# A change to a kernel

A Trainium2 kernel in Tile for eight cores. Each change is traced through the code before it is run; then its result is given, and at the end why.

## The inputs

From the reference program:

~~~python
D_MODEL = 1024
BATCH = 1
SEQ = 2048
DEPTH = 2
MEM_LEN = 256
MIX_W = D_MODEL
GROUP_W = MIX_W // 4
N_FOX_HEADS = 4
N_SB_HEADS = 4
N_MLA_HEADS = 4
N_MEM_HEADS = 4
HEAD_DIM = GROUP_W // 4
MLA_Q_RANK = 256
MLA_KV_RANK = 128
MLA_NOPE = HEAD_DIM
MLA_ROPE = 32
MLA_V = GROUP_W // N_MLA_HEADS
ROPE_THETA = 10000.0
BLOCK_Q = 128
LN_EPS = 1e-5
RMS_EPS = 1e-6
FOX_FORGET_BIAS_INIT = 3.0
DEEPNORM_ALPHA = (2 * DEPTH) ** 0.25
DEEPNORM_BETA = (8 * DEPTH) ** -0.25
SPLIT_SIZES = (GROUP_W, GROUP_W, GROUP_W, N_FOX_HEADS,
               GROUP_W, GROUP_W, GROUP_W,
               MLA_Q_RANK, MLA_KV_RANK, MLA_ROPE,
               GROUP_W,
               MIX_W)
IN_COLS = sum(SPLIT_SIZES)
kernel_name = 'hybrid_fox_stickbreak_mla_memory_deepnorm'
_drawn_inputs = setup_float32
def setup_float32(seed: int = 0) -> dict:
    key = jax.random.key(0)
    ks = jax.random.split(key, 18)
    f32 = jnp.float32
    nrm = lambda k, shape: jax.random.normal(k, shape, f32)
    return {
        'x': nrm(ks[0], (BATCH, SEQ, D_MODEL)),
        'mem': nrm(ks[1], (BATCH, MEM_LEN, D_MODEL)),
        'ln_in_g': 1.0 + 0.02 * nrm(ks[2], (D_MODEL,)),
        'ln_in_b': 0.02 * nrm(ks[3], (D_MODEL,)),
        'mem_ln_g': 1.0 + 0.02 * nrm(ks[4], (D_MODEL,)),
        'mem_ln_b': 0.02 * nrm(ks[5], (D_MODEL,)),
        'w_in': nrm(ks[6], (DEPTH, D_MODEL, IN_COLS)) * D_MODEL ** -0.5,
        'b_forget': FOX_FORGET_BIAS_INIT + 0.1 * nrm(ks[7], (DEPTH, N_FOX_HEADS)),
        'mla_q_norm_g': 1.0 + 0.02 * nrm(ks[8], (DEPTH, MLA_Q_RANK)),
        'w_mla_q_up': nrm(ks[9], (DEPTH, MLA_Q_RANK, N_MLA_HEADS * (MLA_NOPE + MLA_ROPE))) * MLA_Q_RANK ** -0.5,
        'mla_kv_norm_g': 1.0 + 0.02 * nrm(ks[10], (DEPTH, MLA_KV_RANK)),
        'w_mla_kv_up': nrm(ks[11], (DEPTH, MLA_KV_RANK, N_MLA_HEADS * (MLA_NOPE + MLA_V))) * MLA_KV_RANK ** -0.5,
        'w_mem_kv': nrm(ks[12], (DEPTH, D_MODEL, 2 * GROUP_W)) * D_MODEL ** -0.5,
        'w_out': nrm(ks[13], (DEPTH, MIX_W, D_MODEL)) * (MIX_W ** -0.5 * DEEPNORM_BETA),
        'ln_g': 1.0 + 0.02 * nrm(ks[14], (DEPTH, D_MODEL)),
        'ln_b': 0.02 * nrm(ks[15], (DEPTH, D_MODEL)),
    }
def setup_float32(seed=0):
    import zlib
    import numpy as np
    out = dict(_drawn_inputs(seed))
    spreads = {}
    factors = {'mem': 3.798,
     'ln_in_g': 2.77,
     'ln_in_b': 2.906,
     'mem_ln_g': 8.0,
     'mem_ln_b': 8.0,
     'b_forget': 64.0,
     'mla_q_norm_g': 8.0,
     'w_mla_q_up': 3.846,
     'mla_kv_norm_g': 8.0,
     'w_mla_kv_up': 3.198,
     'w_mem_kv': 3.494}
    for name, (base, spread) in spreads.items():
        noise = np.random.default_rng([zlib.crc32(name.encode()), seed]).standard_normal(out[name].shape)
        drawn = base * np.exp(spread * noise) if base else spread * noise
        out[name] = __import__('jax').numpy.asarray(drawn.astype(out[name].dtype))
    for name, factor in factors.items():
        out[name] = (out[name] * factor).astype(out[name].dtype)
    return out
def setup_inputs():
    return {k: jnp.asarray(v).astype(jnp.bfloat16) for k, v in setup_float32(0).items()}
~~~

## The kernel

This version passes the check below. Parts that the changes do not touch are left out, as marked.

~~~python
import numpy as np
from concourse import bass, mybir
F32 = mybir.dt.float32
F16 = mybir.dt.float16
BF = mybir.dt.bfloat16
AF = mybir.ActivationFunctionType
ALU = mybir.AluOpType
AX = mybir.AxisListType
GROUPS = [list(range(8))]
NEG = -1.0e30
ALPHA = 4 ** 0.25
MLA_SCALE = 96 ** -0.5
# ... lines 13 to 15 left out
def _tables():
    p = np.arange(128)
    R, m = p // 16, p % 16
    key = 8 * m + R
    tneg = np.where(key[:, None] >= key[None, :], -1.0, 0.0).astype(np.float16)
# ... lines 21 to 27 stand in the diff
        for s in range(2):
            for i in range(2):
                k = 8 * (m + 16 * i) + R
# ... lines 31 to 36 stand in the diff
    for c in range(8):
        pos = (8 * np.arange(256) + c).astype(np.float32)
        ang = (pos[None, :] * inv[:, None]).astype(np.float32)
        co, si = np.cos(ang), np.sin(ang)
        cs[c, 0] = np.tile(np.concatenate([co, co], 0), (4, 1))
        cs[c, 1] = np.tile(np.concatenate([-si, si], 0), (4, 1))
# ... lines 43 to 49 stand in the diff
    tneg_np, tri_np, m2_np, mt_np, cs_np = _tables()
    import ml_dtypes
    d_tneg = nc.inline_tensor(tneg_np, name="c_tneg")
    d_tri = nc.inline_tensor(tri_np, name="c_tri")
    d_m2 = nc.inline_tensor(m2_np, name="c_mtwo")
    d_mt = nc.inline_tensor(mt_np, name="c_mt")
    d_cs = nc.inline_tensor(cs_np, name="c_cs")
    eye = np.eye(128, dtype=np.float32)
    d_i32 = nc.inline_tensor(eye, name="c_eyef")
    d_i16 = nc.inline_tensor(eye.astype(np.float16), name="c_eyeh")
    d_ibf = nc.inline_tensor(eye.astype(ml_dtypes.bfloat16), name="c_eyeb")
    pid = nc.partition_id()
# ... lines 62 to 68 stand in the diff
        psp = es.enter_context(tc.psum_pool(name="psp", bufs=4))
        def ps_tile(dt=F32, n=512):
            return psp.tile([128, n], dt, tag="ps", name="ps")
        def big_tile():
            return big.tile([128, 1024], F32, tag="big", name="bigt")
        i32 = cp.tile([128, 128], F32, name="i32")
        i16 = cp.tile([128, 128], F16, name="i16")
        ibf = cp.tile([128, 128], BF, name="ibf")
        tneg = cp.tile([128, 128], F16, name="tneg")
        nones = cp.tile([128, 128], F16, name="nones")
# ... lines 79 to 95 stand in the diff
            src = ins[name_dram] if l is None else ins[name_dram][l]
            nc.scalar.dma_start(out=t[:, 0:n], in_=src.rearrange("(k p) -> p k", p=128), )
            f = cp.tile([128, 8], F32, name="lf_" + name_dram + str(l))
            nc.vector.tensor_copy(out=f[:, 0:n], in_=t[:, 0:n])
            return f
# ... lines 101 to 127 stand in the diff
        VM = pp.tile([128, 16, 260], F16, name="VM")
# ... lines 129 to 146 stand in the diff
                return PT[:, 0:2048].rearrange("p (t w) -> p t w", t=8)[:, 2 * j:2 * j + 2, 32 * j:256]
            return PT[:, 2048:3072].rearrange("p (t w) -> p t w", t=8)[:, 2 * j - 8:2 * j - 6, 32 * j - 128:128]
        def pt_blk(PT, t, b):
            if t < 8:
                return PT[:, t * 256 + b * 128:t * 256 + b * 128 + 128]
            return PT[:, 2048 + (t - 8) * 128:2048 + (t - 7) * 128]
        def next_pt():
# ... lines 154 to 192 stand in the diff
                ps = ps_tile()
                for b in range(2):
                    nc.tensor.transpose(out=ps[:, b * 128:(b + 1) * 128], in_=n[:, b, kt * 128:(kt + 1) * 128], identity=i32[:])
                nc.scalar.activation(out=hi[:, kt, :], in_=ps[:, 0:256], func=AF.Identity, bias=bb[:, kt:kt + 1], scale=g[:, kt:kt + 1])
                if lo is not None:
                    tmp = tp.tile([128, 256], F32, name="thl", bufs=1)
                    nc.vector.tensor_scalar(out=tmp[:], in0=ps[:, 0:256], scalar1=g[:, kt:kt + 1], scalar2=bb[:, kt:kt + 1], op0=ALU.mult, op1=ALU.add)
                    nc.vector.tensor_tensor(out=lo[:, kt, :], in0=tmp[:], in1=hi[:, kt, :], op=ALU.subtract)
        def projT(ps_ap, wv, c0, hs):
            n = 8 * len(hs)
            i = 0
            for hT in hs:
                for kt in range(8):
                    nc.tensor.matmul(ps_ap, lhsT=wv[:, kt, c0:c0 + 128], rhs=hT[:, kt, :], start=(i == 0), stop=(i == n - 1))
                    i += 1
        def projR(ps_ap, wv, n, hs, b):
            k = 8 * len(hs)
            i = 0
            for hT in hs:
                for kt in range(8):
                    nc.tensor.matmul(ps_ap, lhsT=hT[:, kt, b * 128:(b + 1) * 128], rhs=wv[:, kt, 0:n], start=(i == 0), stop=(i == k - 1))
                    i += 1
        def v4(ap, e=65):
            return ap.rearrange("p (h e) -> p h e", e=e)
# ... lines 217 to 220 left out
        def split_heads(ps, hi, lo, hp, scale, perm=False):
            for e in range(2):
                h = 2 * hp + e
                if perm:
                    nc.scalar.mul(out=aperm(hi[0:64, h, :]), in_=tperm(ps[64 * e:64 * e + 64, 0:256]), mul=scale)
                else:
                    nc.scalar.mul(out=hi[0:64, h, :], in_=ps[64 * e:64 * e + 64, 0:256], mul=scale)
            if lo is not None:
                hu = tp.tile([128, 256], F16, name="hu", bufs=1)
                nc.scalar.mul(out=hu[:], in_=ps[:, 0:256], mul=scale)
                lu = tp.tile([128, 256], F16, name="lu", bufs=1)
                nc.vector.scalar_tensor_tensor(out=lu[:], in0=ps[:, 0:256], scalar=scale, in1=hu[:], op0=ALU.mult, op1=ALU.subtract)
                for e in range(2):
                    nc.vector.tensor_copy(out=lo[0:64, 2 * hp + e, :], in_=lu[64 * e:64 * e + 64, :])
        def max_causal(h, Q, K, rows, mx):
            m1 = tp.tile([128, 1], F32, name="m1")
            for (qb, kb) in ((0, 0), (1, 0), (1, 1)):
                bt = big_tile()
                for c in range(2):
                    nc.tensor.matmul(bt[:, c * 512:(c + 1) * 512].rearrange("p (r t) -> p r t", t=8), lhsT=Q[0:rows, h, qb * 128:(qb + 1) * 128],
                                     rhs=K[0:rows, h, 1024 * c:1024 * c + 1024].rearrange("p (r t) -> p r t", t=16)[:, :, 8 * kb:8 * kb + 8], start=True, stop=True)
                if qb == 1 and kb == 0:
                    nc.vector.tensor_reduce(out=m1[:], in_=bt[:], axis=AX.X, op=ALU.max)
# ... lines 244 to 256 stand in the diff
                ps = ps_tile()
                pv = ps[:, 0:2 * W].rearrange("p (i w) -> p i w", i=2)
                nc.tensor.matmul(pv[:, :, 0:32], lhsT=ibf[:], rhs=mt[:, msk, :].rearrange("p (i w) -> p i w", i=2), start=True, stop=False, skip_group_check=True)
# ... lines 260 to 273 left out
        def pv_causal(h, PT, V):
            ps = ps_tile()
            for b in range(2):
                nt = 8 * (b + 1)
                for t in range(nt):
                    nc.tensor.matmul(ps[:, b * 128:b * 128 + 65], lhsT=pt_blk(PT, t, b), rhs=V[:, t, h * 65:(h + 1) * 65],
                                     start=(t == 0), stop=(t == nt - 1))
            return ps
        def gate_out(ps, col, mix, sg, norm=True):
            if norm:
                rz = tp.tile([128, 2], F32, name="rz")
# ... lines 285 to 291 stand in the diff
            offs.append(o)
            o += 256 - 32 * (t // 2)
        TOT = o
# ... lines 295 to 325 stand in the diff
            wKF = wslot(l, LCOLS["fk"], 256)
            wckv = wp.tile([128, 2080], BF, tag="w", name="w")
# ... lines 328 to 338 left out
            for s in range(2):
                for k in range(2):
                    dst = wqr[:, s, k, :].rearrange("p (h e) -> p h e", h=4)
                    src = wqu[:, k, 0:384].rearrange("p (h e) -> p h e", h=4)
                    if s == 0:
                        nc.gpsimd.tensor_copy(out=dst, in_=src[:, :, 64:96])
                    else:
                        nc.gpsimd.tensor_copy(out=dst[:, :, 0:16], in_=src[:, :, 80:96])
# ... lines 347 to 359 stand in the diff
                def bcast_v(sem, Vall, Vmine, acq, f=260):
                    for b in range(2):
                        bcast(sem, Vall[:, 8 * b:8 * b + 8, :], Vmine[:, b, :], "R (t m) f -> S (R m) t f", acq, sizes=dict(m=16))
# ... lines 363 to 372 left out
                for hp in range(2):
                    ps = ps_tile()
                    projT(ps[:, 0:256], wKF, hp * 128, hi_only)
                    split_heads(ps, KFm, None, hp, 1.0, perm=True)
                bcast(0, KF[0:64], KFm[0:64], "R p h f -> S p h R f", KF[0:64])
# ... lines 378 to 384 stand in the diff
                rr = tp.tile([128, 256], F32, name="rr", bufs=1)
                nc.vector.tensor_scalar(out=rr[:], in0=ps2[:, 0:256], scalar1=1.0 / 128, scalar2=1e-6, op0=ALU.mult, op1=ALU.add)
# ... lines 387 to 392 left out
                if split:
                    nc.vector.tensor_tensor(out=ckh[:, 1, :], in0=cn[:], in1=ckh[:, 0, :], op=ALU.subtract)
                ns = 2 if split else 1
                KMm = tp.tile([128, 2, 4, 256], F16, name="KMm", bufs=1)
# ... lines 397 to 403 stand in the diff
                for h in range(4):
                    nc.gpsimd.tensor_copy(out=aperm(KMm[64:96, 0, h, :]), in_=tperm(r1[64:96, :]))
                if split:
# ... lines 407 to 416 left out
                for b in range(2):
                    ps = ps_tile()
# ... lines 419 to 427 stand in the diff
                    ps = ps_tile()
                    projT(ps[:, 0:256], wKS, hp * 128, hi_only)
                    nc.scalar.copy(out=aperm(KSm[:, hp, :]), in_=tperm(ps[:, 0:256]))
                for b in range(2):
                    ps = ps_tile()
                    projR(ps[:, 0:256], wVS, 256, hi_only, b)
# ... lines 434 to 446 stand in the diff
                projT(ps[:, 0:256], wMQ, hp * 128, hs)
                split_heads(ps, QE, QEL if split else None, hp, 0.125)
            wQF = wslot(l, LCOLS["fq"], 256)
            for hp in range(2):
                ps = ps_tile()
                projT(ps[:, 0:256], wQF, hp * 128, hi_only)
# ... lines 453 to 459 stand in the diff
            ps2 = ps_tile()
            for k in range(2):
                nc.tensor.matmul(ps2[:, 0:256], lhsT=ones32[:], rhs=cs2[:, k, :], start=(k == 0), stop=(k == 1))
# ... lines 463 to 467 left out
            for k in range(2):
                cn = tp.tile([128, 256], F32, name="cn", bufs=1)
                nc.vector.scalar_tensor_tensor(out=cn[:], in0=psc[:, k * 512:k * 512 + 256], scalar=gq[l][:, k:k + 1], in1=rr[:], op0=ALU.mult, op1=ALU.mult)
# ... lines 471 to 477 stand in the diff
                    for k in range(2):
                        nc.tensor.matmul(ps_ap, lhsT=wap(k), rhs=cqh[:, s, k, :], start=(i == 0), stop=(i == 2 * ns - 1))
# ... lines 480 to 486 left out
            psu = ps_tile()
            qup(psu[:, 0:256], lambda k: wqr[:, 0, k, :])
# ... lines 489 to 495 stand in the diff
            hu = tp.tile([128, 256], F16, name="hu", bufs=1)
            nc.scalar.copy(out=hu[:], in_=r1[:])
# ... lines 498 to 505 left out
            for hp in range(2):
                ps = ps_tile()
# ... lines 508 to 545 stand in the diff
                for b in range(2):
                    for kt in range(2):
# ... lines 548 to 560 left out
            Fh = tp.tile([128, 2, 64], F16, name="Fh")
            nc.vector.tensor_scalar(out=Fh[:, 0, :], in0=Ft[:], scalar1=1.0 / 64, scalar2=None, op0=ALU.mult)
# ... lines 563 to 580 stand in the diff
                    tm.append((lambda t: KMf[0:96, h, t::16], QML[0:96, h, :]))
# ... lines 582 to 598 stand in the diff
                    if t == 14:
# ... lines 600 to 616 stand in the diff
                v = t[:, 0:2048].rearrange("p (k n) -> p k n", k=2)
                nc.sync.dma_start(out=v, in_=ins["w_out"][l, i * 256:(i + 1) * 256, :].rearrange("(k p) c -> p k c", p=128))
# ... lines 619 to 625 left out
            for b in range(2):
                bt = big_tile()
# ... lines 628 to 633 left out
            if l == 0:
                transpose_hl(n0, hT, None, g1, b1)
# ... lines 636 to 654 stand in the diff
~~~

## The check

Each version is built for the chip and then run in the instruction-level simulator with its race detector on. The run must end, and the outputs must be finite and agree with the reference within bounds. A version can fail by a data race, a semaphore race, a deadlock, NaN or inf, wrong values, a read of memory that it has not written, or a refusal by the build. The simulator fills memory that was never written with NaN and refuses most reads of bytes that still belong to an earlier tile. Tile gives a tile its slot at its first write; tiles of one tag take their slots in the order in which the code first writes them, while other ready work may be reordered; a deadlock over slots is found when the kernel is built. The race detector takes semaphore waits and drains, with what follows from them, as order. Queue order serves between TensorE's matmuls and transposes, except in the row-tile case below; on another engine it does not order a compute instruction's write after an earlier compute instruction's read, whatever the distance. It also counts as data races, when nothing orders them, two engines on one PSUM bank and 32-partition quadrant, reads included; two matmuls from different row tiles of one tiling mode into one bank and quadrant; and two Pool instructions in which different Q7 cores both read or both write the same 16 partitions, the cores being counted from each operand's start partition. A wait on an engine's compute instruction covers its earlier compute instructions. Most reads of SBUF or PSUM bytes last written under another tensor's name are refused, padding included.

## Change 1, to the kernel above

~~~diff
--- before.py
+++ after.py
@@ -21,7 +21,7 @@
     tri = np.where(key[:, None] <= key[None, :], 1.0, 0.0).astype(np.float32)
     mq = np.arange(128)
     m2 = np.zeros((8, 128, 8, 128), np.float32)
-    mt = np.zeros((8, 2, 128, 2, 32), np.float32)
+    mt = np.zeros((8, 3, 128, 2, 32), np.float32)
     for c in range(8):
         vis = (8 * np.arange(128)[None, None, :] + np.arange(8)[None, :, None]) <= (8 * mq[:, None, None] + c)
         m2[c] = np.where(vis, 0.0, NEG)
@@ -31,6 +31,8 @@
                 q = 8 * np.arange(32) + c
                 v = (k[:, None] <= q[None, :]) if s == 0 else (k[:, None] < q[None, :])
                 mt[c, s, :, i, :] = np.where(v, 0.0, NEG)
+                if s == 1:
+                    mt[c, 2, :, i, :] = v
     half = 16
     inv = (np.float32(10000.0) ** (-np.arange(half, dtype=np.float32) / np.float32(half))).astype(np.float32)
     cs = np.zeros((8, 2, 128, 256), np.float32)
@@ -43,7 +45,7 @@
     import ml_dtypes
     bf = ml_dtypes.bfloat16
     m2 = m2.reshape(8, 128, 8, 8, 16).transpose(0, 1, 2, 4, 3)
-    return tneg, tri, m2.reshape(8, 128, 1024).astype(bf), mt.reshape(8, 2, 128, 64).astype(bf), cs
+    return tneg, tri, m2.reshape(8, 128, 1024).astype(bf), mt.reshape(8, 3, 128, 64).astype(bf), cs
 def kernel(tc, ins, outs):
     nc = tc.nc
     out = outs[0]
@@ -62,7 +64,7 @@
     from contextlib import ExitStack
     with ExitStack() as es:
         cp = es.enter_context(tc.sbuf_pool(name="consts", bufs=1))
-        wp = es.enter_context(tc.sbuf_pool(name="weights", bufs=5))
+        wp = es.enter_context(tc.sbuf_pool(name="weights", bufs=6))
         pp = es.enter_context(tc.sbuf_pool(name="persist", bufs=1))
         tp = es.enter_context(tc.sbuf_pool(name="temps", bufs=2))
         big = es.enter_context(tc.psum_pool(name="big", bufs=2))
@@ -79,17 +81,17 @@
         tri = cp.tile([128, 128], F32, name="tri")
         ones32 = cp.tile([128, 128], F32, name="ones32")
         m2 = cp.tile([128, 1024], BF, name="m2")
-        mt = cp.tile([128, 2, 64], BF, name="mt")
+        mt = cp.tile([128, 3, 64], BF, name="mt")
         cosr = cp.tile([128, 256], F32, name="cosr")
         sinr = cp.tile([128, 256], F32, name="sinr")
         powe = cp.tile([128, 2], F32, name="powe")
         ones16c = cp.tile([128, 16], F32, name="ones16c")
+        d_row = nc.inline_tensor(np.full((1, 8192), 64.0, np.float16), name="c_row")
         xt = tp.tile([128, 2, 1024], BF, tag="fourA", name="xt", bufs=1)
-        memx = tp.tile([128, 2, 1024], BF, tag="fourB", name="memx", bufs=1)
+        memx = tp.tile([32, 1024], BF, tag="QL", name="memx", bufs=1)
         xv = ins["x"].rearrange("b (m c) d -> b c m d", c=8)
         for b in range(2):
             nc.sync.dma_start(out=xt[:, b, :], in_=xv[0, bass.ds(pid, 1), b * 128:(b + 1) * 128, :].rearrange("o p d -> (o p) d"))
-        nc.scalar.dma_start(out=memx[:], in_=ins["mem"][0].rearrange("(b p) d -> p b d", p=128))
         nc.scalar.dma_start(out=i32[:], in_=d_i32[:, :])
         def load_cols(name_dram, l, n=8):
             t = cp.tile([128, 8], BF, name="lc_" + name_dram + str(l))
@@ -101,27 +103,33 @@
         with nc.allow_non_contiguous_dma(reason="small vectors"):
             gin = load_cols("ln_in_g", None)
             bin_ = load_cols("ln_in_b", None)
-            gmem = load_cols("mem_ln_g", None)
-            bmem = load_cols("mem_ln_b", None)
-            g1 = load_cols("ln_g", 0)
-            b1 = load_cols("ln_b", 0)
-            gq = [load_cols("mla_q_norm_g", l, 2) for l in range(2)]
-            gkv = [load_cols("mla_kv_norm_g", l, 1) for l in range(2)]
-        for dst, src in ((i16, d_i16), (ibf, d_ibf), (tneg, d_tneg), (tri, d_tri)):
-            nc.scalar.dma_start(out=dst[:], in_=src[:, :])
-        nc.sync.dma_start(out=m2[:], in_=d_m2[bass.ds(pid, 1), :, :].rearrange("o p d -> (o p) d"))
-        nc.sync.dma_start(out=mt[:], in_=d_mt[bass.ds(pid, 1), :, :, :].rearrange("o s p d -> (o p) s d"))
-        nc.sync.dma_start(out=cosr[:], in_=d_cs[bass.ds(pid, 1), 0, :, :].rearrange("o p d -> (o p) d"))
-        nc.sync.dma_start(out=sinr[:], in_=d_cs[bass.ds(pid, 1), 1, :, :].rearrange("o p d -> (o p) d"))
+        nc.vector.memset(powe[:], -0.5)
+        nc.vector.memset(ones32[:], 1.0)
         nc.vector.memset(nones[:], -1.0)
-        nc.vector.memset(ones32[:], 1.0)
-        nc.vector.memset(powe[:], -0.5)
         nc.vector.memset(ones16c[:], 1.0)
+        memv = ins["mem"][0].rearrange("(k r i) d -> r k i d", k=2, r=8)
+        for k in range(2):
+            nc.sync.dma_start(out=memx[16 * k:16 * k + 16, :], in_=memv[bass.ds(pid, 1), k, :, :].rearrange("o i d -> (o i) d"))
         bfor = cp.tile([128, 2, 4], BF, name="bfor")
         for l in range(2):
             nc.scalar.dma_start(out=bfor[:, l, :], in_=ins["b_forget"][l:l + 1, :].to_broadcast([128, 4]))
+        def late_consts():
+            nonlocal gmem, bmem, g1, b1, gq, gkv
+            with nc.allow_non_contiguous_dma(reason="small vectors"):
+                gkv = [load_cols("mla_kv_norm_g", l, 1) for l in range(2)]
+                gmem = load_cols("mem_ln_g", None)
+                bmem = load_cols("mem_ln_b", None)
+                gq = [load_cols("mla_q_norm_g", l, 2) for l in range(2)]
+                g1 = load_cols("ln_g", 0)
+                b1 = load_cols("ln_b", 0)
+            nc.scalar.dma_start(out=cosr[:], in_=d_cs[bass.ds(pid, 1), 0, :, :].rearrange("o p d -> (o p) d"))
+            nc.scalar.dma_start(out=sinr[:], in_=d_cs[bass.ds(pid, 1), 1, :, :].rearrange("o p d -> (o p) d"))
+            for dst, src in ((i16, d_i16), (ibf, d_ibf), (tneg, d_tneg), (tri, d_tri)):
+                nc.scalar.dma_start(out=dst[:], in_=src[:, :])
+            nc.scalar.dma_start(out=m2[:], in_=d_m2[bass.ds(pid, 1), :, :].rearrange("o p d -> (o p) d"))
+            nc.scalar.dma_start(out=mt[:], in_=d_mt[bass.ds(pid, 1), :, :, :].rearrange("o s p d -> (o p) s d"))
+        gmem = bmem = g1 = b1 = gq = gkv = None
         KF = pp.tile([128, 4, 8, 256], F16, name="KF")
-        KM = pp.tile([128, 4, 8, 256], F16, name="KM")
         KS = pp.tile([128, 2, 8, 256], F16, name="KS")
         VF = pp.tile([128, 16, 260], F16, name="VF")
         VS = pp.tile([128, 16, 260], F16, name="VS")
@@ -129,18 +137,17 @@
         QF = pp.tile([128, 4, 256], F16, name="QF")
         QM = pp.tile([128, 4, 256], F16, name="QM")
         QE = pp.tile([128, 4, 256], F16, name="QE")
-        QEL = pp.tile([128, 4, 256], F16, name="QEL")
         QS = pp.tile([128, 4, 256], F16, name="QS")
-        KEs = [pp.tile([128, 4, 256], F16, name="KE%d" % i) for i in range(2)]
-        KEL = pp.tile([128, 4, 256], F16, name="KEL")
+        KEs = [pp.tile([128, 4, 8, 32], F16, name="KE%d" % i) for i in range(2)]
+        KEL = pp.tile([128, 4, 8, 32], F16, name="KEL")
         VEs = [pp.tile([128, 2, 260], F16, name="VE%d" % i) for i in range(2)]
         Vm = [pp.tile([128, 2, 260], F16, name="Vm" + s) for s in "fsm"]
         spg = pp.tile([128, 16, 4], F32, name="spg")
+        VEm = [pp.tile([32, 260], F16, name="VEm%d" % i) for i in range(2)]
         NPT = 2
         PTs = [pp.tile([128, 3072], F16, name="PT%d" % i) for i in range(NPT)]
         pt_i = [0]
         KFf = KF[:].rearrange("p h r m -> p h (r m)")
-        KMf = KM[:].rearrange("p h r m -> p h (r m)")
         KSf = KS[:].rearrange("p h r m -> p h (r m)")
         def pt_pair(PT, j):
             if j < 4:
@@ -154,39 +161,36 @@
             t = PTs[pt_i[0] % NPT]
             pt_i[0] += 1
             return t
-        for i in range(NPT):
-            nc.gpsimd.memset(PTs[i][:], 0.0)
-        for v in Vm + VEs:
-            nc.gpsimd.memset(v[:].rearrange("p b (h e) -> p b h e", e=65)[:, :, :, 64:65], 2.0)
-        nc.gpsimd.memset(QF[64:96, :, :], 0.0)
-        nc.gpsimd.memset(QF[64:66, :, :], 64.0)
-        nc.gpsimd.memset(QE[64:96, :, :], 0.0)
-        nc.gpsimd.memset(QEL[64:96, :, :], 0.0)
+        def late_memsets():
+            for l in range(2):
+                nc.vector.memset(VEm[l][:].rearrange("p (h e) -> p h e", e=65)[:, :, 64:65], 2.0)
+            nc.gpsimd.memset(QS[:], 0.0)
+            for i in range(NPT):
+                nc.gpsimd.memset(PTs[i][:], 0.0)
+        for v in Vm:
+            nc.vector.memset(v[:].rearrange("p b (h e) -> p b h e", e=65)[:, :, :, 64:65], 2.0)
+        nc.scalar.dma_start(out=KF[64:65].rearrange("o h r m -> o (h r m)"), in_=d_row[:, :])
         for KE in KEs:
-            nc.gpsimd.memset(KE[64:96, :, :], 0.0)
-            nc.gpsimd.memset(KE[96:97, :, :], 64.0)
-        nc.gpsimd.memset(KEL[64:96, :, :], 0.0)
-        nc.gpsimd.memset(KF[64:96, :, :, :], 0.0)
-        nc.gpsimd.memset(KF[96:97, :, :, :], 64.0)
-        nc.gpsimd.memset(KM[96:97, :, :, :], 64.0)
-        nc.gpsimd.memset(QS[:], 0.0)
+            nc.scalar.dma_start(out=KE[64:65].rearrange("o h r m -> o (h r m)"), in_=d_row[:, 0:1024])
+        for i in range(2):
+            nc.scalar.dma_start(out=QF[65 + i:66 + i].rearrange("o h m -> o (h m)"), in_=d_row[:, 0:1024])
         def wslot(l, c0, n, eng=None):
             t = wp.tile([128, 2080], BF, tag="w", name="w")
             v = t[:, 0:8 * n].rearrange("p (k n) -> p k n", k=8)
             (eng or nc.sync).dma_start(out=v, in_=ins["w_in"][l, :, c0:c0 + n].rearrange("(k p) c -> p k c", p=128))
             return v
-        def ln_norm(src, dst):
+        def ln_norm(src, dst, P=128, nb=2):
             mv = tp.tile([128, 2, 2], F32, name="mv")
-            for b in range(2):
+            for b in range(nb):
                 st = tp.tile([128, 2, 6], F32, name="st")
                 for i in range(2):
-                    nc.vector.bn_stats(out=st[:, i, :], in_=src[:, b, i * 512:(i + 1) * 512])
-                nc.vector.bn_aggr(out=mv[:, b, :], in_=st[:])
+                    nc.vector.bn_stats(out=st[0:P, i, :], in_=src[:, b, i * 512:(i + 1) * 512])
+                nc.vector.bn_aggr(out=mv[0:P, b, :], in_=st[0:P])
             rs = tp.tile([128, 2], F32, name="rs")
-            nc.gpsimd.tensor_scalar(out=rs[:], in0=mv[:, :, 1], scalar1=1e-5, scalar2=None, op0=ALU.add)
-            nc.gpsimd.tensor_tensor(out=rs[:], in0=rs[:], in1=powe[:], op=ALU.pow)
-            for b in range(2):
-                nc.vector.tensor_scalar(out=dst[:, b, :], in0=src[:, b, :], scalar1=mv[:, b, 0:1], scalar2=rs[:, b:b + 1],
+            nc.gpsimd.tensor_scalar(out=rs[0:P, 0:nb], in0=mv[0:P, 0:nb, 1], scalar1=1e-5, scalar2=None, op0=ALU.add)
+            nc.gpsimd.tensor_tensor(out=rs[0:P, 0:nb], in0=rs[0:P, 0:nb], in1=powe[0:P, 0:nb], op=ALU.pow)
+            for b in range(nb):
+                nc.vector.tensor_scalar(out=dst[:, b, :], in0=src[:, b, :], scalar1=mv[0:P, b, 0:1], scalar2=rs[0:P, b:b + 1],
                                         op0=ALU.subtract, op1=ALU.mult)
         def transpose_hl(n, hi, lo, g, bb):
             for kt in range(8):
@@ -244,13 +248,13 @@
                 else:
                     nc.vector.tensor_tensor_reduce(out=bt[:], in0=bt[:], in1=m2[:], scale=1.0, scalar=(-3.0e38 if qb == 0 else m1[:]),
                                                    op0=ALU.add, op1=ALU.max, accum_out=mx[:, qb:qb + 1])
-        def put_row(mx2, Q, h):
+        def put_row(mx2, Q, h, rp):
             ms = tp.tile([128, 2], F16, name="ms")
             nc.vector.tensor_scalar(out=ms[:], in0=mx2, scalar1=-1.0 / 64.0, scalar2=None, op0=ALU.mult)
             ps = ps_tile()
             for b in range(2):
                 nc.tensor.matmul(ps[:, b * 128:(b + 1) * 128], lhsT=ms[:, b:b + 1].to_broadcast([128, 128]), rhs=i16[:], start=True, stop=True)
-            nc.vector.tensor_copy(out=Q[96:97, h, :], in_=ps[96:97, 0:256])
+            nc.vector.tensor_copy(out=Q[rp:rp + 1, h, :], in_=ps[rp:rp + 1, 0:256])
         def st_pairs(h, terms, msk, PT, func=AF.Exp, extra=None, outf=None):
             for j in range(8):
                 W = 256 - 32 * j
@@ -285,7 +289,7 @@
                 nc.vector.reciprocal(out=rz[:], in_=ps[:, 0:256].rearrange("p (b e) -> p b e", b=2)[:, :, 64])
             for b in range(2):
                 nc.vector.scalar_tensor_tensor(out=mix[:, b, col:col + 64], in0=ps[:, b * 128:b * 128 + 64], scalar=(rz[:, b:b + 1] if norm else 0.5),
-                                               in1=sg[:, b, col:col + 64], op0=ALU.mult, op1=ALU.mult)
+                                               in1=sg[:, b, col % 256:col % 256 + 64], op0=ALU.mult, op1=ALU.mult)
         offs = []
         o = 0
         for t in range(16):
@@ -295,31 +299,51 @@
         n0 = pp.tile([128, 2, 1024], F32, name="n0")
         hT = pp.tile([128, 8, 256], F16, name="hT")
         hTl = tp.tile([128, 8, 256], F16, tag="hl", name="hTl", bufs=1)
-        memP = tp.tile([128, 2, 8, 256], F16, tag="sg", name="memP", bufs=1)
-        memT, memTl = memP[:, 0], memP[:, 1]
-        mn = tp.tile([128, 2, 1024], F32, tag="big18", name="mn", bufs=1)
         ln_norm(xt, n0)
         transpose_hl(n0, hT, hTl, gin, bin_)
-        ln_norm(memx, mn)
-        transpose_hl(mn, memT, memTl, gmem, bmem)
+        late_consts()
+        def mem_kv(bcast, KEm, KEmL):
+            mn = tp.tile([32, 1, 1024], F32, tag="mix", name="mn", bufs=1)
+            ln_norm(memx[:].rearrange("p (o d) -> p o d", o=1), mn, P=32, nb=1)
+            mT = tp.tile([128, 2, 8, 32], F16, name="mT", bufs=1)
+            ps = ps_tile()
+            for kt in range(8):
+                nc.tensor.transpose(out=ps[:, kt * 32:(kt + 1) * 32], in_=mn[:, 0, kt * 128:(kt + 1) * 128], identity=i32[0:32, 0:32])
+            tmp = tp.tile([128, 256], F32, name="thl", bufs=1)
+            for kt in range(8):
+                nc.vector.tensor_scalar(out=tmp[:, kt * 32:(kt + 1) * 32], in0=ps[:, kt * 32:(kt + 1) * 32], scalar1=gmem[:, kt:kt + 1], scalar2=bmem[:, kt:kt + 1], op0=ALU.mult, op1=ALU.add)
+            nc.scalar.copy(out=mT[:, 0].rearrange("p k m -> p (k m)"), in_=tmp[:])
+            nc.vector.tensor_tensor(out=mT[:, 1].rearrange("p k m -> p (k m)"), in0=tmp[:], in1=mT[:, 0].rearrange("p k m -> p (k m)"), op=ALU.subtract)
+            for l in range(2):
+                wmk = wp.tile([128, 2080], BF, tag="w", name="w")[:, 0:2048].rearrange("p (k n) -> p k n", k=8)
+                wmv = wp.tile([128, 2080], BF, tag="w", name="w")[:, 0:2048].rearrange("p (k n) -> p k n", k=8)
+                nc.sync.dma_start(out=wmk, in_=ins["w_mem_kv"][l, :, 0:256].rearrange("(k p) c -> p k c", p=128))
+                nc.sync.dma_start(out=wmv, in_=ins["w_mem_kv"][l, :, 256:512].rearrange("(k p) c -> p k c", p=128))
+                nn = 2 if l == 0 else 1
+                for cg in range(2):
+                    ps = ps_tile()
+                    for i in range(nn):
+                        for kt in range(8):
+                            nc.tensor.matmul(ps[:, 0:32], lhsT=wmk[:, kt, cg * 128:(cg + 1) * 128], rhs=mT[:, i, kt, :], start=(i == 0 and kt == 0), stop=(i == nn - 1 and kt == 7))
+                    for e in range(2):
+                        src = ps[64 * e:64 * e + 64, 0:32].rearrange("p (k a) -> p a k", k=2)
+                        hi = KEm[0:64, l, 2 * cg + e, :].rearrange("p (a k) -> p a k", k=2)
+                        nc.scalar.copy(out=hi, in_=src)
+                        if l == 0:
+                            nc.vector.tensor_tensor(out=KEmL[0:64, 2 * cg + e, :].rearrange("p (a k) -> p a k", k=2), in0=src, in1=hi, op=ALU.subtract)
+                ps = ps_tile()
+                for kt in range(8):
+                    nc.tensor.matmul(ps[0:32, 0:256], lhsT=mT[:, 0, kt, :], rhs=wmv[:, kt, :], start=(kt == 0), stop=(kt == 7))
+                nc.vector.tensor_copy(out=v4(VEm[l][:])[:, :, 0:64], in_=ps[0:32, 0:256].rearrange("p (h e) -> p h e", e=64))
+            for l in range(2):
+                bcast(4, KEs[l][0:64], KEm[0:64, l], "R p h f -> S p h R f", KEs[l][0:64])
+                bcast(4, VEs[l][:], VEm[l][:], "R (k m) f -> S (R m) k f", VEs[l][:], sizes=dict(m=16))
+            bcast(4, KEL[0:64], KEmL[0:64], "R p h f -> S p h R f", KEL[0:64])
+        KEm = pp.tile([128, 2, 4, 32], F16, name="KEm")
+        KEmL = pp.tile([128, 4, 32], F16, name="KEmL")
         for l in range(2):
             split = l == 0
-            wmk = wp.tile([128, 2080], BF, tag="w", name="w")[:, 0:2048].rearrange("p (k n) -> p k n", k=8)
-            wmv = wp.tile([128, 2080], BF, tag="w", name="w")[:, 0:2048].rearrange("p (k n) -> p k n", k=8)
-            nc.sync.dma_start(out=wmk, in_=ins["w_mem_kv"][l, :, 0:256].rearrange("(k p) c -> p k c", p=128))
-            nc.sync.dma_start(out=wmv, in_=ins["w_mem_kv"][l, :, 256:512].rearrange("(k p) c -> p k c", p=128))
-            mems = [memT, memTl] if split else [memT]
-            for hp in range(2):
-                ps = ps_tile()
-                projT(ps[:, 0:256], wmk, hp * 128, mems)
-                split_heads(ps, KEs[l], KEL if split else None, hp, 1.0)
-            for b in range(2):
-                ps = ps_tile()
-                projR(ps[:, 0:256], wmv, 256, [memT], b)
-                nc.vector.tensor_copy(out=v4(VEs[l][:, b, :])[:, :, 0:64], in_=ps[:, 0:256].rearrange("p (h e) -> p h e", e=64))
-        for l in range(2):
-            split = l == 0
-            KE, VE = KEs[l], VEs[l]
+            KE, VE = KEs[l][:].rearrange("p h r m -> p h (r m)"), VEs[l]
             hs = [hT, hTl] if split else [hT]
             hi_only = [hT]
             wVF = wslot(l, LCOLS["fv"], 260)
@@ -347,13 +371,17 @@
                         nc.gpsimd.tensor_copy(out=dst[:, :, 16:32], in_=src[:, :, 64:80])
             wVS = wslot(l, LCOLS["sv"], 256)
             wKS = wslot(l, LCOLS["sk"], 256)
-            KML = None
-            if split:
-                KML = tp.tile([128, 4, 8, 256], F16, tag="big18", name="KML", bufs=1)
-                KMLf = KML[:].rearrange("p h r m -> p h (r m)")
-            shared = [KF[0:64], KM[0:96], KS[:], VF[:], VS[:], VM[:], spg[:]] + ([KML[0:96]] if split else [])
+            U = tp.tile([128, 18432], F16, tag="U", name="U", bufs=1)
+            KM = U[:, 0:8192].rearrange("p (h r m) -> p h r m", h=4, r=8)
+            KML = U[:, 8192:16384].rearrange("p (h r m) -> p h r m", h=4, r=8)
+            KMf = U[:, 0:8192].rearrange("p (h f) -> p h f", h=4)
+            KMLf = U[:, 8192:16384].rearrange("p (h f) -> p h f", h=4)
+            nc.scalar.dma_start(out=KM[96:97].rearrange("o h r m -> o (h r m)"), in_=d_row[:, :])
+            shared = [KF[0:64], KS[:], VF[:], VS[:], VM[:], spg[:], U[0:96, 0:16384 if split else 8192]]
+            if l == 0:
+                shared += [KEs[0][0:64], KEs[1][0:64], VEs[0][:], VEs[1][:], KEL[0:64]]
             waits = []
-            with tc.collective(replica_groups=GROUPS, shared_outs=shared, sems=4) as cc:
+            with tc.collective(replica_groups=GROUPS, shared_outs=shared, sems=5) as cc:
                 def bcast(sem, dst, src, pat, acq, **kw):
                     inc = cc.remote_dma_broadcast_einops(dst, src, remote_sem=cc.sems[sem], repeat=pat, **kw)
                     waits.append((sem, inc, acq))
@@ -378,7 +406,7 @@
                 bcast_v(0, VF, Vm[0], VF[:])
                 ps = ps_tile()
                 projT(ps[:, 0:256], wckv, 0, hs)
-                cs = tp.tile([128, 256], F32, name="csq", bufs=1)
+                cs = tp.tile([128, 256], F32, tag="csq", name="csq", bufs=1)
                 nc.scalar.square(out=cs[:], in_=ps[:, 0:256])
                 ps2 = ps_tile()
                 nc.tensor.matmul(ps2[:, 0:256], lhsT=ones32[:], rhs=cs[:], start=True, stop=True)
@@ -397,7 +425,7 @@
                 psr = ps_tile()
                 projT(psr[:, 0:256], wckv, 128, hs)
                 r1 = tp.tile([128, 256], F32, name="r1", bufs=1)
-                r2 = tp.tile([128, 256], F32, name="r2", bufs=1)
+                r2 = tp.tile([128, 256], F32, tag="csq", name="r2", bufs=1)
                 nc.vector.tensor_tensor(out=r1[64:96, :], in0=psr[64:96, 0:256], in1=cosr[64:96, :], op=ALU.mult)
                 nc.vector.tensor_tensor(out=r2[64:96, :], in0=psr[96:128, 0:256], in1=sinr[96:128, :], op=ALU.mult)
                 nc.vector.tensor_tensor(out=r1[64:96, :], in0=r1[64:96, :], in1=r2[64:96, :], op=ALU.add)
@@ -419,9 +447,9 @@
                     for i in range(ns):
                         nc.tensor.matmul(ps[:, 0:256].rearrange("p (h e) -> p h e", h=4), lhsT=ckh[:, i, b * 128:(b + 1) * 128], rhs=wv_ap, start=(i == 0), stop=(i == ns - 1))
                     nc.vector.tensor_copy(out=v4(Vm[2][:, b, :])[:, :, 0:64], in_=ps[:, 0:256].rearrange("p (h e) -> p h e", e=64))
-                bcast(1, KM[0:96], KMm[0:96, 0], "R p h f -> S p h R f", KM[0:96])
+                bcast(1, KM[0:96], KMm[0:96, 0], "R p h f -> S p h R f", U[0:96, 0:8192])
                 if split:
-                    bcast(1, KML[0:96], KMm[0:96, 1], "R p h f -> S p h R f", KML[0:96])
+                    bcast(1, KML[0:96], KMm[0:96, 1], "R p h f -> S p h R f", U[0:96, 8192:16384])
                 bcast_v(2, VM, Vm[2], VM[:])
                 KSm = tp.tile([128, 2, 256], F16, name="KSm", bufs=1)
                 for hp in range(2):
@@ -434,13 +462,20 @@
                     nc.vector.tensor_copy(out=v4(Vm[1][:, b, :])[:, :, 0:64], in_=ps[:, 0:256].rearrange("p (h e) -> p h e", e=64))
                 bcast(3, KS[:], KSm[:], "R p h f -> S p h R f", KS[:])
                 bcast_v(3, VS, Vm[1], VS[:])
-                for s in range(4):
+                if l == 0:
+                    mem_kv(bcast, KEm, KEmL)
+                    late_memsets()
+                last_send = cc.last_trigger
+                for s in range(5 if l == 0 else 4):
                     tot = sum(i for q, i, a in waits if q == s)
                     acq = []
                     for q, i, a in waits:
-                        if q == s and not any(a is z for z in acq):
+                        if q == s and not any(str(a) == str(z) for z in acq):
                             acq.append(a)
                     cc.wait_inc(cc.sems[s], tot, acquire=acq)
+            QEL = tp.tile([128, 4, 256], F16, tag="QL", name="QEL", bufs=1)
+            nc.vector.memset(QE[64:65, :, :], 0.0)
+            nc.vector.memset(QF[64:65, :, :], 0.0)
             wMQ = wslot(l, LCOLS["mq"], 256)
             for hp in range(2):
                 ps = ps_tile()
@@ -453,7 +488,7 @@
                 split_heads(ps, QF, None, hp, 0.125)
             wCQ = wslot(l, LCOLS["cq"], 256)
             psc = big_tile()
-            cs2 = tp.tile([128, 2, 256], F32, name="cs2", bufs=1)
+            cs2 = tp.tile([128, 2, 256], F32, tag="sgc", name="cs2", bufs=2)
             for k in range(2):
                 projT(psc[:, k * 512:k * 512 + 256], wCQ, k * 128, hs)
                 nc.scalar.square(out=cs2[:, k, :], in_=psc[:, k * 512:k * 512 + 256])
@@ -471,7 +506,7 @@
                 nc.scalar.copy(out=cqh[:, 0, k, :], in_=cn[:])
                 if split:
                     nc.vector.tensor_tensor(out=cqh[:, 1, k, :], in0=cn[:], in1=cqh[:, 0, k, :], op=ALU.subtract)
-            QML = tp.tile([128, 4, 256], F16, name="QML", bufs=1)
+            QML = tp.tile([128, 4, 256], F16, tag="QL2", name="QML", bufs=1)
             def qup(ps_ap, wap):
                 i = 0
                 for s in range(ns):
@@ -489,7 +524,7 @@
             pss = ps_tile()
             qup(pss[:, 0:256], lambda k: wqr[:, 1, k, :])
             r1 = tp.tile([128, 256], F32, name="r1", bufs=1)
-            r2 = tp.tile([128, 256], F32, name="r2", bufs=1)
+            r2 = tp.tile([128, 256], F32, tag="csq", name="r2", bufs=1)
             nc.vector.scalar_tensor_tensor(out=r1[:], in0=psu[:, 0:256], scalar=MLA_SCALE, in1=cosr[:], op0=ALU.mult, op1=ALU.mult)
             nc.vector.scalar_tensor_tensor(out=r2[:], in0=pss[:, 0:256], scalar=MLA_SCALE, in1=sinr[:], op0=ALU.mult, op1=ALU.mult)
             nc.vector.tensor_tensor(out=r1[:], in0=r1[:], in1=r2[:], op=ALU.add)
@@ -508,38 +543,41 @@
                 projT(ps[:, 0:256], wQS, hp * 128, hi_only)
                 for e in range(2):
                     nc.scalar.mul(out=QS[64 * e:64 * e + 64, 2 * hp + e, :], in_=ps[64 * e:64 * e + 64, 0:256], mul=0.125)
-            sg = tp.tile([128, 2, 1024], F32, tag="sg", name="sg", bufs=1)
-            for c in range(4):
+            def gate(c):
+                sg = tp.tile([128, 2, 256], F32, tag="sgc", name="sg", bufs=2)
                 wG = wslot(l, LCOLS["gate"] + 256 * c, 256)
                 for b in range(2):
                     ps = ps_tile()
                     projR(ps[:, 0:256], wG, 256, hi_only, b)
                     th = tp.tile([128, 256], F32, name="th", bufs=1)
                     nc.scalar.activation(out=th[:], in_=ps[:, 0:256], func=AF.Tanh, scale=0.5)
-                    nc.vector.scalar_tensor_tensor(out=sg[:, b, c * 256:(c + 1) * 256], in0=th[:], scalar=1.0, in1=ps[:, 0:256], op0=ALU.add, op1=ALU.mult)
+                    nc.vector.scalar_tensor_tensor(out=sg[:, b, :], in0=th[:], scalar=1.0, in1=ps[:, 0:256], op0=ALU.add, op1=ALU.mult)
+                return sg
             gB = tp.tile([128, 2, 1024], BF, tag="fourA", name="gB", bufs=1)
             gsrc = (ins["ln_in_g"], ins["ln_in_b"]) if l == 0 else (ins["ln_g"][0], ins["ln_b"][0])
             for i in range(2):
                 nc.scalar.dma_start(out=gB[:, i, :], in_=gsrc[i].rearrange("(o d) -> o d", o=1).to_broadcast([128, 1024]))
-            for b in range(2):
-                nc.gpsimd.tensor_tensor(out=n0[:, b, :], in0=n0[:, b, :], in1=gB[:, 0, :], op=ALU.mult)
-                nc.gpsimd.tensor_tensor(out=n0[:, b, :], in0=n0[:, b, :], in1=gB[:, 1, :], op=ALU.add)
-            mix = tp.tile([128, 2, 1024], F16, name="mix", bufs=1)
+            with tc.issue_after(last_send.ins):
+                for b in range(2):
+                    nc.gpsimd.tensor_tensor(out=n0[:, b, :], in0=n0[:, b, :], in1=gB[:, 0, :], op=ALU.mult)
+                    nc.gpsimd.tensor_tensor(out=n0[:, b, :], in0=n0[:, b, :], in1=gB[:, 1, :], op=ALU.add)
+            mix = tp.tile([128, 2, 1024], F16, tag="mix", name="mix", bufs=1)
+            sg = gate(3)
             mxe = tp.tile([128, 2, 4], F32, name="mxe")
             for b in range(2):
                 bt = big_tile()
                 for h in range(4):
-                    nc.tensor.matmul(bt[:, h * 256:(h + 1) * 256], lhsT=QE[0:96, h, b * 128:(b + 1) * 128], rhs=KE[0:96, h, :], start=True, stop=True)
+                    nc.tensor.matmul(bt[:, h * 256:(h + 1) * 256], lhsT=QE[0:65, h, b * 128:(b + 1) * 128], rhs=KE[0:65, h, :], start=True, stop=True)
                 nc.vector.tensor_reduce(out=mxe[:, b, :], in_=bt[:].rearrange("p (h k) -> p h k", h=4), axis=AX.X, op=ALU.max)
             for h in range(4):
-                put_row(mxe[:, :, h], QE, h)
+                put_row(mxe[:, :, h], QE, h, 64)
                 ps = ps_tile()
                 for kt in range(2):
-                    tm = [(KE[0:97], QE[0:97])]
+                    tm = [(KE[0:65], QE[0:65])]
                     if split:
-                        tm += [(KE[0:96], QEL[0:96]), (KEL[0:96], QE[0:96])]
+                        tm += [(KE[0:64], QEL[0:64]), (KEL[0:64].rearrange("p h r m -> p h (r m)"), QE[0:64])]
                     for i, (k_, q_) in enumerate(tm):
-                        nc.tensor.matmul(ps[:, kt * 256:(kt + 1) * 256], lhsT=k_[:, h, kt * 128:(kt + 1) * 128], rhs=q_[:, h, :], start=(i == 0), stop=(i == len(tm) - 1))
+                        nc.tensor.matmul(ps[:, kt * 256:(kt + 1) * 256], lhsT=k_[:, h, kt::2], rhs=q_[:, h, :], start=(i == 0), stop=(i == len(tm) - 1))
                 PE_ = tp.tile([128, 2, 256], F16, name="PE_")
                 nc.scalar.activation(out=PE_[:], in_=ps[:].rearrange("p (k q) -> p k q", k=2), func=AF.Exp)
                 po = ps_tile()
@@ -563,18 +601,20 @@
             nc.vector.scalar_tensor_tensor(out=Fh[:, 1, :], in0=Ft[:], scalar=1.0 / 64, in1=Fh[:, 0, :], op0=ALU.mult, op1=ALU.subtract)
             for i in range(2):
                 for h in range(4):
-                    nc.sync.dma_start(out=KFf[64 + i:65 + i, h, :].rearrange("o (p t) -> o p t", t=16), in_=Fh[:, i, h * 16:(h + 1) * 16])
+                    (nc.sync if h % 2 else nc.scalar).dma_start(out=KFf[65 + i:66 + i, h, :].rearrange("o (p t) -> o p t", t=16), in_=Fh[:, i, h * 16:(h + 1) * 16])
+            sg = gate(0)
             for h in range(4):
                 mx = tp.tile([128, 2], F32, name="mx")
-                max_causal(h, QF, KFf, 66, mx)
-                put_row(mx[:], QF, h)
+                max_causal(h, QF, KFf, 67, mx)
+                put_row(mx[:], QF, h, 64)
                 PT = next_pt()
-                st_pairs(h, [(lambda t: KFf[0:97, h, t::16], QF[0:97, h, :])], 0, PT)
+                st_pairs(h, [(lambda t: KFf[0:67, h, t::16], QF[0:67, h, :])], 0, PT)
                 gate_out(pv_causal(h, PT, VF), h * 64, mix, sg)
+            sg = gate(2)
             for h in range(4):
                 mx = tp.tile([128, 2], F32, name="mx")
                 max_causal(h, QM, KMf, 96, mx)
-                put_row(mx[:], QM, h)
+                put_row(mx[:], QM, h, 96)
                 PT = next_pt()
                 tm = [(lambda t: KMf[0:97, h, t::16], QM[0:97, h, :])]
                 if split:
@@ -582,17 +622,24 @@
                     tm.append((lambda t: KMLf[0:96, h, t::16], QM[0:96, h, :]))
                 st_pairs(h, tm, 0, PT)
                 gate_out(pv_causal(h, PT, VM), 512 + h * 64, mix, sg)
-            for h in range(4):
-                hp = h // 2
-                SA = tp.tile([128, 2, 1, TOT], F16, tag="big18", name="SA", bufs=1)
-                for j in range(8):
-                    nc.gpsimd.memset(SA[:, 1, :, offs[2 * j + 1]:offs[2 * j + 1] + 32], 0.0)
-                for e in range(1):
-                    tm = [(lambda t: KSf[:, hp, t::16], QS[:, h, :])]
-                    st_pairs(h, tm, 1, None, func=AF.Softplus,
-                             outf=lambda j: SA[:, 0, e, offs[2 * j]:offs[2 * j] + 2 * (256 - 32 * j)].rearrange("p (i w) -> p i w", i=2))
-                for t in range(14, -1, -1):
-                    j = t // 2
+            sg = gate(1)
+            U2 = tp.tile([128, 18432], F16, tag="U", name="U", bufs=1)
+            SA = U2[:].rearrange("p (s h f) -> p s h f", s=2, h=4)
+            for j in range(8):
+                nc.gpsimd.memset(SA[:, 1, :, offs[2 * j + 1]:offs[2 * j + 1] + 32], 0.0)
+            for j in range(7, -1, -1):
+                W = 256 - 32 * j
+                for h in range(4):
+                    ps = ps_tile()
+                    for i in range(2):
+                        nc.tensor.matmul(ps[:, i * W:(i + 1) * W], lhsT=KSf[:, h // 2, 2 * j + i::16], rhs=QS[:, h, 32 * j:256], start=True, stop=True)
+                    nc.scalar.activation(out=SA[:, 0, h, offs[2 * j]:offs[2 * j] + 2 * W], in_=ps[:, 0:2 * W], func=AF.Softplus)
+                for i in range(2):
+                    ap = SA[:, 0, :, offs[2 * j + i]:offs[2 * j + i] + 32]
+                    nc.vector.tensor_tensor(out=ap, in0=ap, in1=mt[:, 2, 32 * i:32 * i + 32].unsqueeze(1).to_broadcast([128, 4, 32]), op=ALU.mult)
+                for t in (2 * j + 1, 2 * j):
+                    if t == 15:
+                        continue
                     j1 = (t + 1) // 2
                     W1 = 256 - 32 * j1
                     dst = SA[:, 1, :, offs[t] + 32 * (j1 - j):offs[t] + 32 * (j1 - j) + W1]
@@ -600,17 +647,17 @@
                         nc.vector.tensor_copy(out=dst, in_=SA[:, 0, :, offs[15]:offs[15] + W1])
                     else:
                         nc.vector.tensor_tensor(out=dst, in0=SA[:, 1, :, offs[t + 1]:offs[t + 1] + W1], in1=SA[:, 0, :, offs[t + 1]:offs[t + 1] + W1], op=ALU.add)
-                for e in range(1):
-                    PT = next_pt()
-                    def extra(t, j):
-                        W = 256 - 32 * j
-                        r = [(tneg[:], SA[:, 0, e, offs[t]:offs[t] + W])]
-                        if t < 15:
-                            r.append((nones[:], SA[:, 1, e, offs[t]:offs[t] + W]))
-                        return r
-                    tm = [(lambda t: KSf[:, hp, t::16], QS[:, h, :])]
-                    st_pairs(h, tm, 1, PT, extra=extra)
-                    gate_out(pv_causal(h, PT, VS), 256 + h * 64, mix, sg, norm=False)
+            for h in range(4):
+                PT = next_pt()
+                def extra(t, j):
+                    W = 256 - 32 * j
+                    r = [(tneg[:], SA[:, 0, h, offs[t]:offs[t] + W])]
+                    if t < 15:
+                        r.append((nones[:], SA[:, 1, h, offs[t]:offs[t] + W]))
+                    return r
+                tm = [(lambda t: KSf[:, h // 2, t::16], QS[:, h, :])]
+                st_pairs(h, tm, 1, PT, extra=extra)
+                gate_out(pv_causal(h, PT, VS), 256 + h * 64, mix, sg, norm=False)
             wO = []
             for i in range(4):
                 t = wp.tile([128, 2080], BF, tag="w", name="w")
@@ -636,19 +683,20 @@
         gB = tp.tile([128, 2, 1024], BF, tag="fourA", name="gB", bufs=1)
         for i, nm in enumerate(("ln_g", "ln_b")):
             nc.scalar.dma_start(out=gB[:, i, :], in_=ins[nm][1:2, :].to_broadcast([128, 1024]))
-        ob = tp.tile([128, 2, 1024], BF, tag="fourB", name="ob", bufs=1)
+        ob = tp.tile([128, 2, 1024], BF, tag="mix", name="ob", bufs=1)
         for b in range(2):
             nc.vector.tensor_tensor(out=n0[:, b, :], in0=n0[:, b, :], in1=gB[:, 0, :], op=ALU.mult)
             nc.vector.tensor_tensor(out=ob[:, b, :], in0=n0[:, b, :], in1=gB[:, 1, :], op=ALU.add)
         ov = out.rearrange("b (m c) d -> b m c d", c=8)
         kf_bf = KF[:].rearrange("p h r m -> p (h r m)").rearrange("p (r f) -> p r f", r=8).bitcast(BF)
-        km_bf = KM[:].rearrange("p h r m -> p (h r m)").rearrange("p (r f) -> p r f", r=8).bitcast(BF)
+        U3 = tp.tile([128, 18432], F16, tag="U", name="U", bufs=1)
+        km_bf = U3[:, 0:8192].rearrange("p (r f) -> p r f", r=8).bitcast(BF)
         dsts = [kf_bf, km_bf]
-        with tc.collective(replica_groups=GROUPS, shared_outs=[KF[:], KM[:]], sems=2) as cc:
+        with tc.collective(replica_groups=GROUPS, shared_outs=[KF[:], U3[:, 0:8192]], sems=2) as cc:
             incs = []
             for b in range(2):
                 incs.append(cc.remote_dma_broadcast_einops(dsts[b], ob[:, b, :], remote_sem=cc.sems[b], repeat="R p f -> S p R f"))
             for b in range(2):
-                cc.wait_inc(cc.sems[b], incs[b], acquire=[(KF, KM)[b][:]])
+                cc.wait_inc(cc.sems[b], incs[b], acquire=[KF[:] if b == 0 else U3[:, 0:8192]])
         for b in range(2):
             nc.sync.dma_start(out=ov[0, b * 128:(b + 1) * 128, :, :], in_=dsts[b])
~~~

### Trace

1. The hunks, in order.
 - `mt` grows from 2 to 3 masks; mask 2 is the 0/1 form of mask 1.
 - Pool `weights` goes from 5 to 6 bufs.
 - `memx` becomes [32,1024] under tag "QL"; `d_row` (64.0) is new.
 - Constant loads move into `late_consts()`.
 - `KM` and `QEL` leave the persist pool; `KEs` and `KEL` become [128,4,8,32]; `VEm` is two [32,260] tiles.
 - `late_memsets()` now holds the `VEm`, `QS` and `PTs` memsets; the rows of 64.0 come by DMA.
 - `ln_norm` takes `P` and `nb`; `put_row` takes a row number.
 - `mem_kv` computes 32 memory rows per core and broadcasts them on semaphore 4.
 - `KM` and `KML` become views of `U`, [128,18432] F16 under tag "U", bufs=1; `SA` is a later tile of that tag.
 - Tags "csq", "sgc", "QL2" and "mix" are shared; the gates are computed one group at a time.
 - FoX rows move to 64..66; stick-breaking is done for four heads together; the tail uses `U3`.

2. Masks. `mt[c, 2, :, i, :] = v` runs only where `s == 1`, so it is the strict mask of mask 1. Both reshapes say 3 and the tile is `[128, 3, 64]`. Slice `mt[:, 2, 32*i:32*i+32]` holds the mask of tile i of a pair. Consistent.

3. Space, roughly, per partition. Gone: KM 16384, QEL 2048, "big18" 16384, "sg" 8192, "fourB" 4096, cs2 2048, r2 1024; total 50176. Added: one weight slot 4160, U 36864, "sgc" 4096, "QL" 2048, mT 1024, KEm 512, KEmL 256, VEm 1040, mt about 128; total 50128. Growth is nil, and "mix" stays at 4096 (mn 1024 fp32, ob 2048 BF). No space refusal arises.

4. Row 64. Does the maximum read a written row? `nc.vector.memset(QE[64:65, :, :], 0.0)` and the same for QF run in each layer before the score matmuls. KE and KF row 64 come by DMA from `d_row`: 1024 and 8192 elements, which match 4*8*32 and 4*8*256. QF rows 65 and 66 get 64.0, and KF rows 65 and 66 get Fh through `KFf[65 + i:66 + i, ...]`. The maximum sees row 64 as 0 × 64 for a head whose `put_row` has not yet run; `put_row(..., h, 64)` writes only head h. The MLA path keeps row 96, written in U by `KM[96:97]`.

5. Memory row mapping. `"(k r i) d -> r k i d"` gives core r, partition 16k+i, memory row 128k+16r+i. The key copy puts column 16k+a at f = 2a+k, so after the broadcast `k_[:, h, kt::2]` selects k = kt in order 16R+a. The values go through `"R (k m) f -> S (R m) k f"` with m=16 to partition 16R+m, block k. Keys and values agree.

6. Writers of `VEm` before its first read. In `mem_kv` the only write is `nc.vector.tensor_copy(out=v4(VEm[l][:])[:, :, 0:64], ...)`. With e=65 that covers columns 0..63, 65..128, 130..193 and 195..258; columns 64, 129, 194 and 259 are left. Then `bcast(4, VEs[l][:], VEm[l][:], "R (k m) f -> S (R m) k f", ...)` reads all 260 columns. Who writes the four ones-columns?

7. The old loop `for v in Vm + VEs` is now `for v in Vm`, so neither `VEs` nor `VEm` is covered there. The one remaining writer is `nc.vector.memset(VEm[l][:].rearrange("p (h e) -> p h e", e=65)[:, :, 64:65], 2.0)` inside `late_memsets()`. The calls are:
`mem_kv(bcast, KEm, KEmL)`
`late_memsets()`
So in program order the memset follows both sends, for l = 0 and for l = 1.

8. Could scheduling put the memset ahead? Dependencies are recorded per instruction from the tile's access history, so the later memset becomes a write after the send's read and waits for it. No earlier write of those columns exists for the send to depend on. `VEm` is a persist tile with its own slot, so the bytes have never been written: 32 partitions × 4 columns × 2 layers on each core. The send reads the simulator's NaN fill. At the receivers column 64 of each head of `VEs` feeds the memory group's PV matmul as its normaliser, whose reciprocal scales `mix`. The fault is certain on every schedule, in layer 0's collective.

9. The other late memsets. `QS[:]` and `PTs` are first used after the collective, and `late_memsets` is called inside it for l == 0, so their order is right. `KEm` and `KEmL` rows 0..63 are written for all four heads (2*cg+e) before their sends, and only `[0:64]` is sent. `memx` gets both 16-row DMAs before `ln_norm`.

10. `late_consts()` follows `transpose_hl(n0, hT, hTl, gin, bin_)`, which uses only i32, gin and bin_, loaded earlier. `gmem` is read later, in `mem_kv`, and `nonlocal` binds after the `None` assignment. Sound.

11. Tag "U": U is written first by the `KM[96:97]` DMA, and U2 first by the gap memsets after the MLA heads in program order. TOT = 2*(256+...+32) = 2304, and 2*4*2304 = 18432. Trip j=7: W=32, t=15 is skipped, t=14 copies offs[15]. Middle trip j=3, t=7: j1=4, W1=128, it reads offs[8], made at j=4; t=6 reads offs[7], W1=160, with the zeroed first 32. Last trip j=0: t=0 reads offs[1], 256 wide. All is written before use.

12. PSUM in that loop: two starting matmuls, W columns each, at most 512 fp32, in one bank. The Trainium skill's PSUM page says `first_mm` clears written bits and not data, and no accumulation follows, so both halves survive. "sgc" with two slots takes cs2, gate 3, gate 0, gate 2, gate 1, each first written after its predecessor's use in code order; no cycle appears.

13. Weighing. The only firm fault is steps 6 to 8: `VEm`'s ones-columns are sent before anything has written them. Every schedule meets it at the layer 0 send, before any output. NaN further on is the same fault seen later. The forecast is a read of never-written memory, with a NaN report as the alternative label.

Verdict before the run: it reads memory that it has not written, or goes out of bounds (chance of passing: 4 in 100).

### Result

The version read memory that it had not written, or went out of bounds.

~~~text
concourse.bass_interp.WorkerFailure: Worker process crashed during simulation: 5 (exit code 1), 6 (exit code 1)
Worker 5 raised RuntimeError: Attempt to read data for sbuf tensor VEm0_172 (id: 44) accessed memory that's partially uninitialized
(The other workers' errors are in this exception's `raised`, and on stderr.)
~~~

## Trying a fix

Steps 6 to 8 found this fault. `VEm0_172` in worker 5's error is `VEm[0]`, partially uninitialized in its four ones-columns. One repair is to write the 2.0 before either send; hoisting the memset for both layers out of `late_memsets()` does so and mends the same slip in `VEm[1]`.

~~~diff
--- before.py
+++ after.py
@@ -162,7 +162,7 @@
             pt_i[0] += 1
             return t
+        for l in range(2):
+            nc.vector.memset(VEm[l][:].rearrange("p (h e) -> p h e", e=65)[:, :, 64:65], 2.0)
         def late_memsets():
-            for l in range(2):
-                nc.vector.memset(VEm[l][:].rearrange("p (h e) -> p h e", e=65)[:, :, 64:65], 2.0)
             nc.gpsimd.memset(QS[:], 0.0)
             for i in range(NPT):
~~~

The memsets now precede `mem_kv`, so each `VEm` send reads 256 copied columns and 4 columns of 2.0, and Tile orders it after both writers. No tile, slot, semaphore count or byte of space changes. The memsets of `QS` and `PTs` stay before their first use. The remaining risk is a second fault that the early stop hid, in the shared tag "U", the collective waits or the rearranged stick-breaking loop; those lines recount soundly, so a pass is likely. Chance of passing: 85 in 100.

The patched version passed the check.

The pass confirms that both `VEm` tiles are fully written before their sends; the patched version was not run on a chip. The patch cures the fault and keeps the change, giving up only the late place of these two memsets. The hunks on tag "U", the shared tags and the stick-breaking loop passed together with the rest; no run tested one of them alone.

## Why change 1 failed

The rule that decides the case is the simulator's check on unwritten memory, stated with the check and shown by the message. Of the writes to the bytes it reads, a send here waits only for those that stand before it in the code, since Tile takes its data dependencies from the accesses traced so far.

Before the change, the loop `for v in Vm + VEs` filled the ones-columns of `VEs` on every core ahead of any use, and no core sent them.

A chip would be harmed too: by the code, stale bytes in place of 2.0 would reach `VEs` on every core, and from there the memory heads' normaliser (not run; the end of the memory heads' loop is among the left-out lines, so that last part is inferred from the 65-column layout and `gate_out`).

The trace in hindsight. The forecast was right, and steps 6 to 8 decided it. The count of 32 partitions by 4 columns by 2 layers holds.

Two wordings slip: step 1 lists "QL2" among the shared tags, though in the printed lines only `QML` takes it ("QL" is the tag that `memx` and `QEL` share), and step 2 says both reshapes, though for `mt` one of the two is the `np.zeros` shape. Rechecked: TOT 2304 and 2*4*2304 = 18432; 50176 bytes freed against 50128 added; trips j=7, j=3 and j=0.

The patched version keeps every other hunk and passes, so for this check the hunks on space, the "U" and "sgc" slots, the memory row mapping and the row 64 operands hold together, though none was tested alone. No second fault showed. The receivers' read, with NaN in `mix`, is not shown by the failing run.

To carry over. When initialising writes are moved into a helper that is called later, or a new staging buffer is sent whole, list the columns its producer leaves and check that the write filling them stands in the code before the send.
